# A change to a kernel

A Trainium2 kernel in Tile. Each change is traced through the code before it is run; then its result is given, and at the end why.

## The inputs

From the reference program:

~~~python
D_MODEL = 1024
BATCH = 1
SEQ = 256
DEPTH = 2
PLE_DIM = 256
BLOCK_Q = 128
DIFF_HEADS = 4
DIFF_DK = 64
DIFF_DV = 2 * DIFF_DK
RET_HEADS = 4
RET_DK = 64
RET_DV = 128
RET_CHUNK = 128
FOX_HEADS = 16
FOX_DH = D_MODEL // FOX_HEADS
REL_BUCKETS = 32
REL_MAX_DIST = 128
N_GROUPS = 4
EXPERTS_PER_GROUP = 4
N_EXPERTS = N_GROUPS * EXPERTS_PER_GROUP
TOP_K = 2
D_FF_EXPERT = D_MODEL // 2
DEEPNORM_ALPHA = (2 * DEPTH) ** 0.25
DEEPNORM_BETA = (8 * DEPTH) ** -0.25
LN_EPS = 1e-5
ROPE_BASE = 10000.0
A_QK = DIFF_HEADS * 2 * DIFF_DK
A_V = DIFF_HEADS * DIFF_DV
B_QK = RET_HEADS * RET_DK
B_V = RET_HEADS * RET_DV
EVEN_IN = 2 * A_QK + A_V + 2 * B_QK + 2 * B_V
EVEN_OUT = A_V + B_V
ODD_IN = 3 * FOX_HEADS * FOX_DH + FOX_HEADS
kernel_name = "hybrid_diffattn_retnet_fox_groupmoe"
~~~

The reference program's inputs, by name, type and shape:

~~~text
x: float32 [1, 256, 1024]
p: float32 [2, 1, 256, 256]
rel_bias: float32 [32, 4]
router_w: float32 [1024, 16]
even_w_in: float32 [1, 1024, 3072]
even_w_out: float32 [1, 1024, 1024]
even_lambda: float32 [1, 4, 64]
even_diff_norm: float32 [1, 128]
even_ret_norm: float32 [1, 128]
odd_w_in: float32 [1, 1024, 3088]
odd_b_forget: float32 [1, 16]
odd_w_out: float32 [1, 1024, 1024]
ln_mix_g: float32 [2, 1024]
ln_mix_b: float32 [2, 1024]
ln_ffn_g: float32 [2, 1024]
ln_ffn_b: float32 [2, 1024]
moe_w_gate: float32 [2, 16, 1024, 512]
moe_w_up: float32 [2, 16, 1024, 512]
moe_w_down: float32 [2, 16, 512, 1024]
ple_proj: float32 [2, 256, 1024]
ple_gate: float32 [2, 1024, 1024]
~~~

## The kernel

This version passes the check below. Parts that the changes do not touch are left out, as marked.

~~~python
import math
from contextlib import ExitStack
import numpy as np
import concourse.bass as bass
import concourse.tile as tile
from concourse import mybir
from concourse._compat import with_exitstack
F32 = mybir.dt.float32
FR = mybir.dt.float32r
BF = mybir.dt.bfloat16
F16 = mybir.dt.float16
I32 = mybir.dt.int32
U32 = mybir.dt.uint32
AF = mybir.ActivationFunctionType
OP = mybir.AluOpType
AX = mybir.AxisListType
XSLOT = (0, 1, 4), (3, 0, 4)
D = 1024
S = 256
FF = 512
NE = 16
CAP = 64
ALPHA = 4.0 ** 0.25
EPS = 1e-5
UP = 1024.0
LAM_INIT = 0.8 - 0.6 * math.exp(-0.3 * 0)
NEG = -1e30
DEPTH = 2
NBUF = 18
CUT = 2
NSPL = 4
PPAT = 5
FIXED, LIGHT = 6, 32
UNITS = [(0, 1), (2, 3), (4, 5), (6, 7), (8, 9), (12, 13, 14, 15), (10, 11)]
LAST = len(UNITS) - 1
PLACES = {20: "split", 21: "split", **{j + i: n for j in (14, 37, 58) for i, n in enumerate((0, 1, "late"))}, 79: 0, 22: 2}
EARLY = [("pg", DEPTH - 1, 0, 0), ("pg", DEPTH - 1, 0, 1), ("pg", DEPTH - 1, 1, 0)]
def moe_steps(l):
    def down(p, fh=(0, 1)):
        return [("d", l, e, h) for h in fh for e in UNITS[p]]
    out = []
# ... lines 42 to 61 left out
            def qk(g):
                return [("oqk", g, kh) for kh in range(2)]
            def v(h):
                return [("ov", h, kh) for kh in range(2)]
# ... lines 66 to 70 left out
PLAN = plan()
NCHUNK = len(PLAN)
def stored():
    moe = [(n, l, e, h) for l in range(DEPTH) for e in range(NE) for n in "gud" for h in range(2)]
    return moe + [k for k in PLAN if k not in set(moe)]
STORED = stored()
AT = {k: i for i, k in enumerate(STORED)}
PLACE = {}
# ... lines 79 to 85 left out
    def kn(w, k0, c0, nk=4, nc=512):
        return w[k0 * 128:(k0 + nk) * 128, c0:c0 + nc].reshape(nk, 128, nc).transpose(1, 0, 2)
# ... lines 88 to 108 left out
    def __init__(self, parts):
        self.n = 8 // len(parts)
        self.parts = [t.rearrange("p (k t) -> p k t", k=self.n) for t in parts]
    def __getitem__(self, at):
        p, k, t = at
        i = (k.start if isinstance(k, slice) else k) // self.n
        k = slice(k.start - i * self.n, k.stop - i * self.n) if isinstance(k, slice) else k - i * self.n
        return self.parts[i][p, k, t]
def t5_buckets():
    d = np.maximum(np.arange(256), 1).astype(np.float32)
    large = 16 + (np.log(d / np.float32(16)) / np.float32(math.log(8)) * np.float32(16)).astype(np.int32)
    large = np.minimum(large, 31)
    dist = np.arange(256)
    return np.where(dist < 16, dist, large)
C_ID, C_ONE, C_STR, C_CT, C_ST, C_J, C_STAY = 0, 128, 256, 384, 512, 640, 768
# ... lines 124 to 154 left out
P_MG, P_MB, P_FG, P_FB, P_DG, P_RG, P_BF, P_RW, P_WF, P_END = 0, 16, 32, 48, 64, 65, 66, 67, 323, 579
def params(inp):
    p = np.zeros((128, P_END), np.float32)
    def col(a):
        return a.reshape(2, 8, 128).transpose(2, 0, 1).reshape(128, 16)
# ... lines 160 to 172 left out
def trunk(ctx: ExitStack, tc, w, xT_d, pT_d, prm_d, rows_d, rb_d, cst_d, e_d, dt_d, out):
    nc = tc.nc
    PE, ACT, DVE, POOL = nc.tensor, nc.scalar, nc.vector, nc.gpsimd
    const = ctx.enter_context(tc.tile_pool(name="const", bufs=1))
    big = ctx.enter_context(tc.tile_pool(name="big", bufs=1))
    wp = ctx.enter_context(tc.tile_pool(name="wp", bufs=NBUF * CUT))
    wsp = ctx.enter_context(tc.tile_pool(name="wsp", bufs=NSPL))
    small = ctx.enter_context(tc.tile_pool(name="small", bufs=2))
    psum = ctx.enter_context(tc.tile_pool(name="psum", bufs=4, space=bass.MemoryType.PSUM))
    dram = ctx.enter_context(tc.tile_pool(name="dram", bufs=1, space=bass.MemoryType.DRAM))
    def bank(tag, dt=F32):
        return psum.tile([128, 512], dt, name=tag, tag=tag)
    ahead = {}
    pos = [0]
    def room(n=4):
        return [wp.tile([128, 2048 // CUT], F32, name="wt", tag="wt") for _ in range(n * CUT // 4)]
    def quarters(t):
        return [x[:, j:j + 512] for x in t for j in range(0, x.shape[-1], 512)]
    ranked = {}
    def source(key, c):
        if key[0] in ("g", "u", "d") and key[2] >= FIXED:
            l = key[1]
            of = w[(l * NE + FIXED) * 6:(l + 1) * NE * 6].rearrange("(x j) p c -> x j p c", j=6)
            if callable(ranked[l]):
                ranked[l] = ranked[l]()
            return of[bass.ds(ranked[l][key[2] - FIXED], 1), "gud".index(key[0]) * 2 + key[3], :, c]
        return w[AT[key], :, c]
    def fetch(n=1):
        for _ in range(n):
            i = pos[0]
            if i >= NCHUNK:
                return
            place = PLACE.get(i)
            if place == "split":
                t = [wsp.tile([128, 512], F32, name="wt", tag=g) for g in ("whi", "wlo") for _ in range(2)]
            elif place is None:
                t = room(2 if PLAN[i][0] == "pp" else 4)
            elif place == "late":
                t = [late[0].tile([128, 2048], F32, name="wt", tag="late")]
            else:
                t = [slot(XSLOT[PLAN[i][1]][place], "wt", shape=(128, 2048))]
            c = 0
            for part in t:
                n = part.shape[-1]
                m = 512 if PLAN[i][0] == "d" and PLAN[i][2] in UNITS[LAST] and PLAN[i][3] else n
                for j in range(0, n, m):
                    nc.sync.dma_start(out=part[:, j:j + m], in_=source(PLAN[i], slice(c + j, c + j + m)))
                c += n
            t = quarters(t)
            ahead[PLAN[i]] = t
            pos[0] += 1
    def take(key, drop=True):
        while key not in ahead:
            fetch()
        return ahead.pop(key) if drop else ahead[key]
    late = [None]
    stay = const.tile([128, C_END - C_STAY], F32, name="stay")
    prm = const.tile([128, P_END], F32, name="prm")
    def slot(i, name, dt=F32, shape=(128, 8, S)):
        return big.tile(list(shape), dt, name=name, tag=f"s{i}")
# ... lines 233 to 237 left out
    rb = const.tile([33, 4], F32, name="rb")
    scr = dram.tile([4, 384], F32, name="scr")
# ... lines 240 to 253 left out
    mhalf = const.tile([128, 8], F32, name="mhalf")
    DVE.memset(mhalf, -0.5)
    warm = const.tile([128, 1], F32, name="warm")
    def preload(after=None):
        with tc.issue_after(after.ins) if after else ExitStack():
            ACT.activation(warm, mhalf[:, 0:1], AF.Exp)
    preload()
    def staying(c, n):
        return stay[:, c - C_STAY:c - C_STAY + n]
    slots, i16, w4, sumr = staying(C_SL, 64), staying(C_I16, 16), staying(C_W4, 4), staying(C_R, 96)
    rw = prm[:, P_RW:P_RW + 256].rearrange("p (k e) -> p k e", k=8)
    wf = prm[:, P_WF:P_WF + 256].rearrange("p (k e) -> p k e", k=8)
    identr = const.tile([128, 128], FR, name="identr")
    ident = identr.bitcast(F32)
    sob = const.tile([128, 256], BF, name="sob")
    onesb, strictb = sob[:, 0:128], sob[:, 128:256]
    rc = const.tile([128, 16], F32, name="rc")
    def centred(l):
        t = wsp.tile([128, 512], F32, name="rt", tag="wlo")
# ... lines 273 to 283 left out
    def rsqrt(out_, in_):
        return POOL.tensor_tensor(out_, in_, mhalf[:, 0:in_.shape[-1]], op=OP.pow)
    def split(hi, lo, src, after=None, eng=None, first=None):
        with tc.issue_after(first.ins) if first else ExitStack():
            i = ACT.activation(hi, src, AF.Copy)
        with tc.issue_after(after.ins) if after else ExitStack():
            return i, (eng or DVE).tensor_tensor(lo, src, hi, op=OP.subtract)
    parted, held = {}, []
    def part(key, j, *how):
        if (key, j) not in parted:
            if held and not how:
                how = held.pop(0)
            parted[key, j] = wsplit(take(key, drop=j == 3)[j], *how)
        return parted[key, j]
    def prepare(keys, n=NSPL):
        for i in range(n):
            part(keys[i // 4], i % 4)
    def early(keys, after):
        for key in keys:
            for j in range(4):
                t = wp.tile([128, 2048 // CUT], FR, name="wf", tag="wt")
                hi, lo = t[:, 0:512], t[:, 512:1024]
                after = split(hi, lo, take(key, drop=j == 3)[j], after[1], None, after[0])
                parted[key, j] = hi, lo
        return after
    def wsplit(src, *how):
        hi = wsp.tile([128, 512], FR, name="whi", tag="whi")
        lo = wsp.tile([128, 512], FR, name="wlo", tag="wlo")
        split(hi, lo, src, *how)
        return hi, lo
    def mm3(o, wa, wb, start, stop):
        for i, (p, q) in enumerate(((0, 0), (1, 0), (0, 1))):
            PE.matmul(o, lhsT=wa[p], rhs=wb[q], start=start and i == 0, stop=stop and i == 2, skip_group_check=True)
    def halves(o):
        return [o[:, 0:256], o[:, 256:512]]
    def proj_T(outs, keys, x2, nblk, then={}, first=(0, 2)):
        ws = {}
        for k in range(8):
            ws[k] = part(keys[k // 4], k % 4)
            steps = [(k, b, i) for j in ((0, 1), (2,)) for b in range(nblk) for i in j] if k < 6 else \
                [(kk, b, i) for b in range(nblk) for kk in (6, 7) for i in range(3)] if k == 7 else []
            for kk, b, i in steps:
                m = PE.matmul(outs[b], lhsT=ws[kk][i % 2][:, b * 128:(b + 1) * 128], rhs=x2[i // 2][:, kk, :],
                              start=kk == 0 and b in first and i == 0, stop=kk == 7 and i == 2, skip_group_check=True)
            if k in then:
                then[k]()
        return m
    def proj_tok(banks, keys, x2, then={}):
        for k in range(8):
            w2 = part(keys[k // 4], k % 4)
            for tt in range(2):
                mm3(banks[tt], [t[:, k, tt * 128:(tt + 1) * 128] for t in x2], w2, k == 0, k == 7)
            if k in then:
                then[k]()
    def layer_norm_T(acc, dst, g0, b0, two, n2=None, residual=None, parts=None, copies=None, parting=None):
        st = [small.tile([128, 2, 6], F32, name="lnst") for _ in range(2)]
        pw = []
        m2 = small.tile([128, 2, 2], F32, name="lnmv", bufs=1)
        v2, r2, nm = [small.tile([128, 2], F32, name=n, bufs=1) for n in ("lnve", "lnrs", "lnnm")]
        def bn(tt, nh):
            DVE.bn_stats(st[tt][:, nh, :], acc[tt][nh])
        def stats(tt):
            tt = slice(tt, tt + 1) if tt is not None else slice(0, 2)
            for i in range(tt.start, tt.stop):
                DVE.bn_aggr(m2[:, i, :], st[i])
            i = DVE.tensor_scalar(v2[:, tt], m2[:, tt, 1], EPS / ALPHA ** 2, 1.0 if parts else UP ** -2, op0=OP.add,
                                  op1=OP.mult)
            pw.append(rsqrt(r2[:, tt], v2[:, tt]))
            return i
        def shift(tt):
            DVE.tensor_scalar(nm[:, tt:tt + 1], m2[:, tt, 0:1], r2[:, tt:tt + 1], -1.0, op0=OP.mult, op1=OP.mult)
        def scaled(tt, nh, o, eng):
            if eng is ACT:
                return ACT.activation(o, acc[tt][nh], AF.Identity, bias=nm[:, tt:tt + 1], scale=r2[:, tt:tt + 1])
            return DVE.tensor_scalar(o, acc[tt][nh], m2[:, tt, 0:1], r2[:, tt:tt + 1], op0=OP.subtract, op1=OP.mult)
        def own(tt):
            return [two.tile([128, 512], F32, name="tok", tag=("a", "aT", "sT", "sT")[2 * tt + nh], bufs=1 + tt)
                    for nh in range(2)]
        def scale(tt, tok, engs):
            shift(tt)
            for nh in range(2):
                scaled(tt, nh, tok[nh], engs[nh])
            return tok
        def transposed(src, j):
            pt = bank("w").rearrange("p (b t) -> p b t", b=4)
            for b in range(4):
                PE.transpose(pt[:, b, :], src[j][:, b * 128:(b + 1) * 128], ident)
            return pt
        def turn(tt, tok, j, eng):
            c = slice(tt * 128, (tt + 1) * 128)
            pt = transposed(tok, j)
            for b in range(4):
                k = 4 * j + b
                g, be = prm[:, g0 + k:g0 + k + 1], prm[:, b0 + k:b0 + k + 1]
                if eng is DVE:
                    DVE.tensor_scalar(dst[:, k, c], pt[:, b, :], g, be, op0=OP.mult, op1=OP.add)
                else:
                    ACT.activation(dst[:, k, c], pt[:, b, :], AF.Identity, bias=be, scale=g)
        def turn_parts(tok):
# ... lines 383 to 389 left out
            def evac(k, o):
                g, be = prm[:, g0 + k:g0 + k + 1], prm[:, b0 + k:b0 + k + 1]
                if o is ACT:
                    return ACT.activation((dst if k else parts[0])[:, k, :], pts[k], AF.Identity, bias=be, scale=g)
                return DVE.tensor_scalar(dst[:, k, :], pts[k], g, be, op0=OP.mult, op1=OP.add)
            def low(k, o):
                return o.tensor_tensor(parts[1][:, k, :], dst[:, k, :], parts[0][:, k, :], op=OP.subtract)
# ... lines 397 to 399 left out
            for ks in ((1,), (2, 3), (4, 5), (6, 7)):
                for k in ks:
                    with tc.issue_after(a.ins):
                        a = evac(k, ACT)
                k2 = slice(ks[0], ks[-1] + 1)
                with tc.issue_after(i.ins):
                    i = DVE.tensor_copy(parts[0][:, k2, :], dst[:, k2, :])
                j = low(k2, DVE if ks[0] < 4 else POOL)
# ... lines 408 to 413 left out
        if parts:
            for tt, nh in ((0, 0), (1, 0), (0, 1)):
                bn(tt, nh)
            with tc.issue_after(stats(0).ins):
                bn(1, 1)
            i = stats(1)
            with tc.issue_after(i.ins):
                shift(0)
                DVE.tensor_scalar(*copies[0], 0.5, None, op0=OP.mult)
            toks = [own(tt) for tt in range(2)]
            for nh in range(2):
                for tt, eng in enumerate((ACT, DVE)):
                    i = scaled(tt, nh, toks[tt][nh], eng)
            with tc.issue_after(i.ins):
                DVE.tensor_scalar(*copies[1], 0.5, None, op0=OP.mult)
            for j in range(3):
# ... lines 430 to 435 left out
        z = [two.tile([128, 512], F32, name="tok", tag="sT") for _ in range(2)]
# ... lines 437 to 453 left out
        def upper(tt, tok, nh, after):
            with tc.issue_after(after.ins):
                ACT.activation(n2[0][:, tt, nh * 512:(nh + 1) * 512], tok[nh], AF.Copy)
        def lower(tt, tok, nh, eng):
            c = slice(nh * 512, (nh + 1) * 512)
            return eng.tensor_tensor(n2[1][:, tt, c], tok[nh], n2[0][:, tt, c], op=OP.subtract)
# ... lines 460 to 463 left out
        def finish(after):
            for nh in range(2):
                upper(1, z, nh, after)
            for j in range(2):
                turn(1, z, j, ACT)
            def rest(behind):
                for nh in range(2):
                    with tc.issue_after(behind):
                        i = lower(1, z, nh, DVE)
                return i.ins
            return rest
        return lt, r2[:, 1:2], finish
    def logits_T(w32, xs, tiles=((0, S),)):
        o = bank("w")
        for t0, t1 in tiles:
            for k in range(8):
                for i, x in enumerate(xs):
                    j = k % 4
                    PE.matmul(o[32 * j:32 * j + 32, t0:t1], lhsT=w32[:, k, :], rhs=x[:, k, t0:t1],
                              start=t0 == 0 and k < 4 and i == 0, stop=k > 3 and i == len(xs) - 1,
                              tile_position=(0, 32 * j), skip_group_check=True)
        t = wsp.tile([128, 512], F32, name="lgT", tag="whi")[:, 0:256]
        return t, DVE.tensor_copy(t, o[:, 0:256])
    def even(x2, y2, acc):
        with ExitStack() as es:
            one = es.enter_context(tc.tile_pool(name="ev1", bufs=1))
            two = es.enter_context(tc.tile_pool(name="ev2", bufs=2))
            dt = one.tile([128, 4, 256], F32, name="dt")
            qka = slot(4, "qka")
            qaT, kaT = qka[:, 0:4, :], qka[:, 4:8, :]
            def heads_T(dst, c0, scale):
                keys = [("ein", c0, kh) for kh in range(2)]
                bk = [bank("acc") for _ in range(2)]
                proj_T([o for t in bk for o in halves(t)], keys, x2, 4)
                for i in range(2):
                    ACT.activation(dst[:, 2 * i:2 * i + 2, :].rearrange("p b t -> p (b t)"), bk[i], AF.Copy,
                                   scale=scale)
# ... lines 501 to 519 left out
            def a_scores(h):
                t = two.tile([128, 2, 384], F32, name="t")
# ... lines 522 to 530 left out
                nm = two.tile([128, 2, 2], F32, name="nm")
                DVE.tensor_reduce(nm[:, 1, :], t[:, :, 0:256], axis=AX.X, op=OP.max, negate=True)
                DVE.tensor_reduce(nm[:, 0, :], t[:, :, 256:384], axis=AX.X, op=OP.max, negate=True)
                rs = two.tile([128, 2, 2], F32, name="rs")
# ... lines 535 to 538 left out
                ri = two.tile([128, 2, 2], F32, name="ri", bufs=4)
                DVE.reciprocal(ri, rs)
                co = two.tile([128, 2], F32, name="co")
# ... lines 542 to 553 left out
            def tok(c0, then={}):
                keys = [("ein", c0, kh) for kh in range(2)]
                bk = [bank("acc") for _ in range(2)]
                proj_tok(bk, keys, x2, then)
                return bk
# ... lines 559 to 561 left out
            lsum = one.tile([128, 2], F32, name="lsum")
            lscr = two.tile([128, 2, 384], F32, name="t")[:, 0, 0:64]
# ... lines 564 to 567 left out
            lexp = one.tile([128, 2], F32, name="lexp")
            ACT.activation(lexp, lsum, AF.Exp)
            nlam = one.tile([128, 1], F32, name="nlam")
            DVE.tensor_tensor(nlam, lexp[:, 1:2], lexp[:, 0:1], op=OP.subtract)
            DVE.tensor_scalar(nlam, nlam, LAM_INIT, None, op0=OP.subtract)
            bias = one.tile([128, 4, 384], F32, name="bias")
# ... lines 574 to 613 left out
            sT = one.tile([128, 4, 384], F32, name="sT", tag="bias")
# ... lines 615 to 625 left out
            def pv(src, v, tt, h, o):
                q = slice(h * 128, (h + 1) * 128)
                PE.matmul(o[:, q], lhsT=src[tt], rhs=v[:, 0, q], start=True, stop=tt == 0)
                if tt:
                    PE.matmul(o[:, q], lhsT=src[2], rhs=v[:, 1, q], start=False, stop=True)
            yh, yl = slot(2, "yh", FR), slot(4, "yl", FR)
            y2.extend((yh, yl))
            gs = one.tile([128, 2], F32, name="gs")
            DVE.tensor_scalar(gs[:, 0:1], prm[:, P_DG:P_DG + 1], (1.0 - LAM_INIT) / ALPHA, None, op0=OP.mult)
            DVE.tensor_scalar(gs[:, 1:2], prm[:, P_RG:P_RG + 1], 1.0 / ALPHA, None, op0=OP.mult)
            def to_yT(src, k0, g, tt):
                pt = bank("w").rearrange("p (b t) -> p b t", b=4)
                for h in range(4):
                    PE.transpose(pt[:, h, :], src[:, h * 128:(h + 1) * 128], ident)
                c = slice(tt * 128, (tt + 1) * 128)
                i = ACT.activation(yh[:, k0:k0 + 4, c], pt, AF.Copy, scale=g)
                DVE.scalar_tensor_tensor(yl[:, k0:k0 + 4, c], pt, g, yh[:, k0:k0 + 4, c],
                                         op0=OP.mult, op1=OP.subtract)
                return i
            def a_val(tt):
# ... lines 646 to 648 left out
                ms = two.tile([128, 4], F32, name="ms")
                y = two.tile([128, 512], F32, name="ya", tag="t")
                for h in range(4):
                    ACT.activation(y[:, 0:128], o[:, h * 128:(h + 1) * 128], AF.Square, accum_out=ms[:, h:h + 1])
                ra = two.tile([128, 4], F32, name="ra")
                for h in range(4):
                    DVE.tensor_copy(ra[:, h:h + 1], apT[h][1][:, tt, 0:1])
                v = two.tile([128, 4], F32, name="v")
# ... lines 657 to 659 left out
                sc = two.tile([128, 4], F32, name="sc")
# ... lines 661 to 666 left out
            def b_val(tt):
# ... lines 668 to 670 left out
                st = two.tile([128, 4, 6], F32, name="bst")
                mv = two.tile([128, 4, 2], F32, name="bmv")
# ... lines 673 to 676 left out
                v = two.tile([128, 4], F32, name="bv")
                DVE.tensor_scalar(v, mv[:, :, 1], EPS, None, op0=OP.add)
                sc = two.tile([128, 4], F32, name="bsc")
                rsqrt(sc, v)
                y = two.tile([128, 512], F32, name="ya", tag="t")
# ... lines 682 to 686 left out
            ya = [a_val(tt) for tt in range(2)]
            def between(tt):
                to_yT(ya[tt], 0, gs[:, 0:1], tt)
                b_val(tt)
            gb = tok(2560, {5: lambda: between(0), 6: lambda: between(1)})
            for tt in range(2):
                ACT.activation(sg[:, tt, :], gb[tt], AF.Silu)
            x = whole(x2, (POOL, 0, 2), (POOL, 2, 4), (POOL, 4, 6), (POOL, 6, 8))
            for tt in range(2):
                DVE.tensor_tensor(yb[tt], yb[tt], sg[:, tt, :], op=OP.mult)
            out_proj(0, x, y2, acc, 0, 0)
            for tt in range(2):
                i = to_yT(yb[tt], 4, gs[:, 1:2], tt)
            preload(i)
            out_proj(0, x, y2, acc, 0, 1)
            for nh in range(2):
                out_proj(0, x, y2, acc, 1, nh)
    def whole(x2, *pieces):
        x = Blocks(room())
        for eng, k0, k1 in pieces:
            eng.tensor_tensor(x[:, k0:k1, :], *[t[:, k0:k1, :].bitcast(F32) for t in x2], op=OP.add)
        return x
    def out_proj(l, x, y2, acc, kh, nh, k0=0, k1=4):
        if not acc:
            for tt in range(2):
# ... lines 712 to 718 left out
        for kk in range(k0, k1):
            ws[kk] = part(("wo", l, kh, nh), kk)
            order = [(kk, tt) for tt in range(2)] if not (kh and nh) else \
                [(q, tt) for tt in range(2) for q in range(4)] if kk == 3 else []
            for q, tt in order:
                k = 4 * kh + q
                mm3(acc[tt][nh], [t[:, k, tt * 128:(tt + 1) * 128] for t in y2], ws[q], False, k == 7)
    def odd(x2, x, y2, acc):
        with ExitStack() as es:
            one = es.enter_context(tc.tile_pool(name="od1", bufs=1))
            two = es.enter_context(tc.tile_pool(name="od2", bufs=2))
            mask = one.tile([128, 256], BF, name="mask")
            POOL.memset(mask[:, 0:128], 0.0)
            DVE.tensor_scalar(mask[:, 128:256], strictb, -NEG, None, op0=OP.mult)
            sel = one.tile([96, 16], BF, name="sel")
# ... lines 734 to 736 left out
            def forget():
                pz = bank("w")
                PE.matmul(pz[0:96, 0:256], lhsT=sumr, rhs=zt.pop(), start=True, stop=True)
                bf = prm[0:96, P_BF:P_BF + 1]
                az, mz = [two.tile([128, 384], F32, name="z", tag="p", bufs=4)[0:96, 0:256] for _ in range(2)]
# ... lines 742 to 748 left out
                part = two.tile([128, 384], BF, name="z", tag="p", bufs=4)[0:96, 0:256]
# ... lines 750 to 754 left out
            cum3 = one.tile([96, 256], BF, name="cum3")
            v_sb = {}
            vv = slot(1, "vv", shape=(128, 4, 512))
            yh, yl = slot(2, "yh", FR), slot(4, "yl", FR)
            y2.extend((yh, yl))
            def values(vh):
                keys = [("ov", vh, kh) for kh in range(2)]
                bk = [bank("acc") for _ in range(2)]
                proj_tok(bk, keys, x2)
                v_sb[vh] = vv[:, 2 * vh:2 * vh + 2, :]
                for tt in range(2):
                    ACT.activation(v_sb[vh][:, tt, :], bk[tt], AF.Copy)
            def qk_proj(g, then={}):
                keys = [("oqk", g, kh) for kh in range(2)]
                bk = [bank("acc") for _ in range(2)]
                m = proj_T([o for t in bk for o in halves(t)], keys, x2, 4, then)
                q = two.tile([128, 2, 256], F32, name="qT")
                k = two.tile([128, 2, 256], F32, name="kT")
                ACT.activation(q.rearrange("p b t -> p (b t)"), bk[0], AF.Copy, scale=-0.125)
                ACT.activation(k.rearrange("p b t -> p (b t)"), bk[1], AF.Copy)
                return q, k, m
            def scores(g, b, q, k):
# ... lines 777 to 783 left out
                for i in range(2):
# ... lines 785 to 790 left out
                    nm = two.tile([128, 2], F32, name="nm", bufs=4)
                    p = two.tile([128, 384], F32, name="p", bufs=4)
# ... lines 793 to 795 left out
                    rs = two.tile([128, 2], F32, name="rs", bufs=4)
# ... lines 797 to 799 left out
                    ri = two.tile([128, 2], F32, name="ri", bufs=4)
# ... lines 801 to 805 left out
            def turn(ps):
                for i in range(2):
                    pt = bank("w")
                    p = ps[i]
                    PE.transpose(pt[:, 0:128], p[:, 256:384], ident)
                    PE.transpose(pt[:, 128:256], p[:, 0:128], ident)
                    PE.transpose(pt[:, 256:384], p[:, 128:256], ident)
                    if i:
                        ACT.activation(p, pt[:, 0:384], AF.Copy)
                    else:
                        DVE.tensor_copy(p, pt[:, 0:384])
# ... lines 817 to 830 left out
            def s1(i):
                pr[i] = scores(i // 2, i % 2, *qk[i // 2][:2])
            def t(i):
                turn(pr[i])
            def s2(i):
                values_T(i // 2, i % 2, pr.pop(i))
            def qk_next(g):
                prepare([("oqk", g, kh) for kh in range(2)])
            def v_next(vh):
                prepare([("ov", vh, kh) for kh in range(2)])
            def o_next(kh, nh):
                prepare([("wo", 1, kh, nh)])
            def o(kh, nh, k0, k1):
                out_proj(1, x, y2, acc, kh, nh, k0, k1)
            qk[0] = qk_proj(0, {6: lambda: zt.append(logits_T(wf, [x])[0])})
            v_next(0)
            with tc.issue_after(qk[0][2].ins):
                forget()
            values(0)
            qk_next(1)
            qk[1] = qk_proj(1, {1: lambda: s1(0)})
            v_next(1)
            t(0), s1(1), s2(0)
# ... lines 854 to 874 left out
    def router(l, lt, rstd, finish, keep, residual, two):
# ... lines 876 to 879 left out
        def new(shape, name, dt=F32):
            return small.tile([128] + shape, dt, name=name, bufs=1)
# ... lines 882 to 886 left out
        for tt, t in ((0, lg[:, 0, :]), (1, lq)):
            DVE.tensor_reduce(nm[:, tt:tt + 1], t, axis=AX.X, op=OP.max, negate=True)
            i = ACT.activation(ex[:, tt, :], t, AF.Exp, bias=nm[:, tt:tt + 1], accum_out=rs[:, tt:tt + 1])
        with tc.issue_after(lm.ins):
            residual(3, 8)
        rest = finish(i)
# ... lines 893 to 921 left out
        M = keep.tile([128, 2, 16], BF, name="r_M")
# ... lines 923 to 927 left out
        pm = PE.matmul(pv[:, 1, :], lhsT=strictb, rhs=M[:, 1, :], start=False, stop=True)
        with tc.issue_after(pm.ins):
            residual(12, 16)
        pos = keep.tile([128, 2, 16], F32, name="r_pos")
# ... lines 932 to 935 left out
        NS = NE - FIXED
        tmp = two.tile([128, 512], F32, name="r_tmp", tag="a", bufs=1)
# ... lines 938 to 942 left out
        rank = keep.tile([128, 16], U32, name="r_rank")
        spos = keep.tile([128, 2, 16], F32, name="r_spos")
        def arranged(out, in_):
            DVE.tensor_tensor(prod, perm[:, None].to_broadcast([128, 2, NS, NS]),
                              in_[:, :, None, FIXED:].to_broadcast([128, 2, NS, NS]), op=OP.mult)
            DVE.tensor_reduce(out[:, :, FIXED:], prod, axis=AX.X, op=OP.add)
        def order(behind):
            with tc.issue_after(behind):
                DVE.tensor_copy(load, cnt)
                DVE.scalar_tensor_tensor(key[:, 0, 0:NS], load[:, FIXED:], 16.0, i16[:, 0:NS], op0=OP.mult, op1=OP.subtract)
            DVE.tensor_scalar(key[:, 1, 0:NS], key[:, 0, 0:NS], -1.0, None, op0=OP.mult)
            for i in range(2):
                DVE.max(out=far[:, i, :], in_=key[:, i, 0:NS])
                DVE.max_index(out=rank[:, i * (NS - 4):i * (NS - 4) + 8], in_max=far[:, i, :], in_values=key[:, i, 0:NS])
            ranked[l] = lambda: nc.values_load_multi_w_load_instructions(
                rank[0:1, 0:NS], engines=[mybir.EngineType.SP], min_val=0, max_val=NS - 1,
                skip_runtime_bounds_check_because="indices of the largest of so many")[1]
            DVE.tensor_tensor(perm, i16[:, None, 0:NS].to_broadcast([128, NS, NS]),
                              rank[:, 0:NS, None].to_broadcast([128, NS, NS]), op=OP.is_equal)
            DVE.tensor_copy(spos[:, :, 0:FIXED], pos[:, :, 0:FIXED])
            arranged(spos, pos)
        def later():
# ... lines 965 to 974 left out
            gate = keep.tile([128, 2, 16], F32, name="r_gate")
            DVE.tensor_tensor(gate, eq[:, :, 0, :], eq[:, :, 1, :], op=OP.add)
            sgate = keep.tile([128, 2, 16], F32, name="r_sgate")
# ... lines 978 to 983 left out
            fm = small.tile([1, 16], F32, name="r_fm")
            DVE.tensor_tensor(fm, load[0:1], cap[0:1], op=OP.is_gt)
            fi = keep.tile([1, 1], I32, name="r_fi")
# ... lines 987 to 992 left out
    def moe(l, hT, n2, acc, keep, two, xs, residual, *lt):
# ... lines 994 to 998 left out
            def gather(q):
                sl[q] = two.tile([128, 2, 8 * CAP], F16, name="sel", tag="a" if q else "aT", bufs=1)[:, :, 0:4 * CAP]
                xg[q] = slot(xs, "xg")
                return select(q, sl[q])
            def together(q):
                us = UNITS[2 * q:2 * q + 2]
                return [us[0] + us[1]] if len(us) == 2 and us[1] == (us[0][-1] + 1, us[0][-1] + 2) else us
            def select(q, sel):
                c = 0
                for es in together(q):
                    n, p = len(es), pos if q == 0 else spos
                    s = LIGHT if es in UNITS and n == 4 else CAP
                    for tt in range(2):
                        i = DVE.tensor_tensor(sel[:, tt, c:c + n * s].rearrange("p (e s) -> p e s", e=n),
                                              slots[:, None, 0:s].to_broadcast([128, n, s]),
                                              p[:, tt, es[0]:es[0] + n, None].to_broadcast([128, n, s]), op=OP.is_equal)
                    c += n * s
                return i
            def rows(q, kbs):
                xt, sel = xg[q], sl[q]
                n = 128 * len(UNITS[2 * q:2 * q + 2])
                os = {kb: bank("w").rearrange("p (b s) -> p b s", b=2)[:, :, 0:n] for kb in kbs}
                for tj in ((0, 1, 2), (3,)):
                    for kb, b, i in [(kb, b, i) for kb in kbs for b in range(2) for i in tj]:
                        tt, j, k = i // 2, i % 2, 2 * kb + b
                        PE.matmul(os[kb][:, b, :], lhsT=n2[j][:, tt, k * 128:(k + 1) * 128], rhs=sel[:, tt, 0:n],
                                  start=b == 0 and i == 0, stop=i == 3, skip_group_check=True)
                for kb in kbs:
                    o = os[kb]
                    for b in range(2):
                        k = 2 * kb + b
                        g, be = prm[:, g0 + k:g0 + k + 1], prm[:, b0 + k:b0 + k + 1]
                        if kb % 2:
                            DVE.tensor_scalar(xt[:, k, 0:n], o[:, b, :], g, be, op0=OP.mult, op1=OP.add)
                        else:
                            ACT.activation(xt[:, k, 0:n], o[:, b, :], AF.Identity, bias=be, scale=g)
            def back(q, after=None):
                nonlocal og, sgate, fi
                if q == 0:
                    with tc.issue_after(after):
                        og, sgate, fi = later()
                s32 = two.tile([128, 2, 4 * CAP], F32, name="sel", tag="a", bufs=1)
                select(q, s32)
                o = bank("w").rearrange("p (b t) -> p b t", b=2)
                sg = bank("w")
                us = UNITS[2 * q:2 * q + 2]
                for b in range(len(us)):
                    for tt in range(2):
                        c = slice(b * 128, (b + 1) * 128)
                        PE.transpose(o[:, b, tt * 128:(tt + 1) * 128], s32[:, tt, c], ident)
                        PE.matmul(sg[:, 16 * b:16 * b + 16], lhsT=s32[:, tt, c], rhs=sgate[:, tt, :],
                                  start=tt == 0, stop=tt == 1, skip_group_check=True)
                st = two.tile([128, 2, 256], FR, name="sT")
                DVE.tensor_copy(st[:, 0:len(us)], o[:, 0:len(us)])
                sT[q] = st
                gg = two.tile([128, 2], F32, name="gg")
                if len(together(q)) < len(us):
                    for i in range(2):
                        r, c = slice(64 * i, 64 * i + 64), us[0][i]
                        DVE.tensor_scalar(gg[r], sg[r, c:c + 19:18], 1.0 / ALPHA, None, op0=OP.mult)
                else:
                    for b, es in enumerate(us):
                        n = 128 // len(es)
                        for i, e in enumerate(es):
                            r = slice(n * i, n * i + n)
                            DVE.tensor_scalar(gg[r, b:b + 1], sg[r, 16 * b + e:16 * b + e + 1], 1.0 / ALPHA, None, op0=OP.mult)
                gsl[q] = gg
            def gate_up(p, between, amid=None):
                ps = {}
                for n in ("g", "u"):
                    if n == "u" and between:
                        between()
                    ps[n] = o = bank("w")
                    ws = {}
                    for kh in range(2):
                        for i, e in enumerate(UNITS[p]):
                            ws[i, kh] = take((n, l, e, kh))
                    for k in range(8):
                        if n == "g" and k == 4 and amid:
                            amid()
                        for i in range(len(UNITS[p])):
                            m = 128 // len(UNITS[p])
                            c = (p % 2) * 128 + m * i
                            PE.matmul(o[m * i:m * i + m, :], lhsT=xg[p // 2][:, k, c:c + m],
                                      rhs=ws[i, k // 4][k % 4], start=k == 0, stop=k == 7)
                return ps
            def act(ps):
                a = two.tile([128, FF], F32, name="a", bufs=1)
                ACT.activation(a, ps["g"], AF.Silu)
                DVE.tensor_tensor(a, a, ps["u"], op=OP.mult)
                return a
            def act_T(p, a):
                pt = bank("w")
                for f in range(4):
                    PE.transpose(pt[:, f * 128:(f + 1) * 128], a[:, f * 128:(f + 1) * 128], ident)
                t = two.tile([128, 4, 128], F32, name="aT", bufs=1)
                DVE.tensor_copy(t.rearrange("p f s -> p (f s)"), pt)
                aT[p] = t
            def down(p):
                ws = {}
                for fh in range(2):
                    for i, e in enumerate(UNITS[p]):
                        ws[i, fh] = take(("d", l, e, fh))
                ob = [bank("w") for _ in range(2)]
                steps = [(f, nh, i) for f in range(4) for nh in range(2) for i in range(len(UNITS[p]))]
                m = 128 // len(UNITS[p])
                if p == LAST:
                    steps.sort(key=lambda s: (s[0] // 2, s[2]))
                for f, nh, i in steps:
                            PE.matmul(ob[nh][m * i:m * i + m, :], lhsT=aT[p][:, f, m * i:m * i + m],
                                      rhs=ws[i, f // 2][2 * (f % 2) + nh],
                                      start=f == 0, stop=f == 3)
                y2 = []
                gg = gsl[p // 2][:, p % 2:p % 2 + 1]
                for nh in range(2):
                    yh, yl = [wsp.tile([128, 512], FR, name=n, tag=n) for n in ("whi", "wlo")]
                    with ExitStack() as es:
                        if last:
                            for i in last:
                                es.enter_context(tc.issue_after(i.ins))
                        last[:] = (ACT.activation(yh, ob[nh], AF.Copy, scale=gg),
                                   DVE.scalar_tensor_tensor(yl, ob[nh], gg, yh, op0=OP.mult, op1=OP.subtract))
                    y2.append((yh, yl))
                return y2
            def scatter(p, y2):
                for nh in range(2):
                    for tt in range(2):
                        for i in range(2):
                            j = PE.matmul(acc[tt][nh], lhsT=sT[p // 2][:, p % 2, tt * 128:(tt + 1) * 128],
                                          rhs=y2[nh][i], start=False,
                                          stop=p == LAST and i == 1, skip_group_check=True)
                return j
            def overflow():
                T = two.tile
# ... lines 1133 to 1135 left out
                for j in range(4):
                    o = bank("w").rearrange("p (b t) -> p b t", b=2)
                    hT.append(wsp.tile([128, 2, S], F32, name="ohT", tag="wlo"))
# ... lines 1139 to 1148 left out
                with tc.For_i(0, 4 * NE) as it:
# ... lines 1150 to 1152 left out
                    for j in range(4):
                        gu[j] = wsp.tile([128, 4, 128], F32, name="ow", tag="whi")
# ... lines 1155 to 1162 left out
                    for i in range(2):
                        for k in range(8):
                            PE.matmul(o[:, i * S:(i + 1) * S], lhsT=gu[2 * i + k // 4][:, k % 4, :], rhs=hT[k // 2][:, k % 2, :],
                                      start=i == 0 and k == 0, stop=k == 7, skip_group_check=True)
                    at = T([128, S], F32, name="oa", tag="a", bufs=1)
                    ACT.activation(at, o[:, 0:S], AF.Silu)
                    DVE.tensor_tensor(at, at, o[:, S:2 * S], op=OP.mult)
                    DVE.tensor_tensor(at, at, ob[:, 0:S], op=OP.mult)
                    for nh in range(2):
                        wt = wsp.tile([128, 512], F32, name="ow", tag="whi")
# ... lines 1173 to 1176 left out
            def pp(half, pT, ppT):
                wpp = take(("pp", l, half))
                out = []
                if l == DEPTH - 1:
                    for tt in range(2):
                        pb = bank("w")
                        for k in range(2):
                            PE.matmul(pb, lhsT=pT[:, k, tt * 128:(tt + 1) * 128], rhs=wpp[k], start=k == 0, stop=k == 1)
                        out.append((ppT.rearrange("p (t h q) s -> p t h (q s)", t=2, h=2)[:, tt, half, :], pb))
                    return out
                for kb in (2 * half, 2 * half + 1):
                    pb = bank("w").rearrange("p (b t) -> p b t", b=2)
                    for b in range(2):
                        for k in range(2):
                            c = (2 * kb + b) % 4 * 128
                            PE.matmul(pb[:, b, :], lhsT=wpp[k][:, c:c + 128], rhs=pT[:, k, :],
                                      start=k == 0, stop=k == 1, skip_group_check=True)
                    out.append((ppT[:, 2 * kb:2 * kb + 2, :], pb))
                return out
            def broadcast():
                gb = slot(XSLOT[l][0], "gb", shape=(128, 2, 2, 512))
                for j, p in enumerate((P_FG, P_FB)):
                    for nh in range(2):
                        o = bank("w")
                        for b in range(4):
                            c = p + 8 * l + 4 * nh + b
                            PE.transpose(o[:, b * 128:(b + 1) * 128], prm[:, c:c + 1].to_broadcast([128, 128]), ident)
                        ACT.activation(gb[:, j, nh, :], o, AF.Copy)
                return gb
            gb = None
            chosen = gather(0)
            behind = rest(chosen.ins)
            rows(0, (0, 1))
            order(behind)
            for p in range(len(UNITS)):
                ps = gate_up(p, (lambda: act_T(0, a)) if p == 1 else
                             None if p % 2 else lambda: back(p // 2, chosen.ins),
                             None if p else lambda: rows(0, (2, 3)))
                a = act(ps)
                if p:
                    y2 = down(p - 1)
                    act_T(p, a)
                    scatter(p - 1, y2)
                if p == LAST and l == DEPTH - 1:
                    last[:] = early(EARLY, last)
                if p % 2 and p < LAST:
                    gather(p // 2 + 1)
                    rows(p // 2 + 1, (0, 1))
                    rows(p // 2 + 1, (2, 3))
                if p == 4:
                    fetch(11)
                    rv = nc.values_load(fi, min_val=0, max_val=1)
                    with tc.If(rv > 0):
                        overflow()
                if p == 5 and l + 1 < DEPTH:
                    centred(l + 1)
                if p == 5 and l == DEPTH - 1:
                    gb = broadcast()
                if p == PPAT:
                    pT = slot(XSLOT[l][1], "pT", shape=(128, 2, S))
                    nc.gpsimd.dma_start(out=pT, in_=pT_d[l])
                    ppT = keep.tile([128, 8, S], F32, name="ppT", tag="late")
                    for o in pp(0, pT, ppT):
                        DVE.tensor_scalar(*o, 0.5, None, op0=OP.mult)
            with tc.issue_after(scatter(LAST, down(LAST)).ins):
                return ppT, pp(1, pT, ppT), gb
    def ple(l, h2T, h22, ppT):
        x2 = slot(3, "xh", FR), slot(0, "xl", FR)
        x0 = Blocks(room())
        def gates(nh):
            keys = [("pg", l, nh, kh) for kh in range(2)]
            gb = [bank("acc") for _ in range(2)]
            proj_T([o for t in gb for o in halves(t)], keys, h22, 4)
            return gb
        def mix(g, nh, b):
            blk = slice(4 * nh + b, 4 * nh + b + 2)
            x = x0[:, blk, :]
            ACT.activation(x, g.rearrange("p (b t) -> p b t", b=2), AF.Tanh, scale=0.5)
            DVE.scalar_tensor_tensor(x, x, 1.0, ppT[:, blk, :], op0=OP.add, op1=OP.mult)
            DVE.tensor_tensor(x, x, h2T[:, blk, :], op=OP.add)
            split(*[t[:, blk, :] for t in x2], x)
        for nh, key in ((0, ("pg", l, 1, 0)), (1, ("oqk", 0, 0))):
            gb = gates(nh)
            prepare([key])
            for i, g in enumerate(gb):
                mix(g, nh, 2 * i)
        return x2, x0
    def ple_out(l, toks, after, h22, pp, gb):
# ... lines 1265 to 1267 left out
        def at(ts, tt, nh):
            c = 2 * tt + nh
            m = ts[0].shape[-1] // 512
            return ts[c // m][:, c % m * 512:(c % m + 1) * 512]
        for nh in range(2):
            for tt in range(2):
                o = at(h, tt, nh)
                with tc.issue_after(after.ins):
                    POOL.tensor_tensor(o, toks[tt][nh], gb[:, 0, nh, :], op=OP.mult)
                POOL.tensor_tensor(o, o, gb[:, 1, nh, :], op=OP.add)
        def mix(g, tt, nh, c, eng=DVE):
            x = at(xs, tt, nh)[:, c]
            ACT.activation(x, g, AF.Tanh, scale=0.5)
            DVE.scalar_tensor_tensor(x, x, 1.0, pp[:, tt, nh, c], op0=OP.add, op1=OP.mult)
            eng.tensor_tensor(x, x, at(h, tt, nh)[:, c], op=OP.add)
            nc.sync.dma_start(out=out[tt * 128:(tt + 1) * 128, 512 * nh + c.start:512 * nh + c.stop], in_=x)
        quarter = [slice(0, 256), slice(256, 512)]
        units = [[(tt, slice(0, 512)) for tt in range(2)], [(tt, c) for tt in range(2) for c in quarter]]
        for nh in range(2):
# ... lines 1287 to 1289 left out
            for k in range(8):
# ... lines 1291 to 1295 left out
                for kk, tt, i, j in steps:
                    PE.matmul(gs[j], lhsT=h22[i % 2][:, kk, tt * 128:(tt + 1) * 128], rhs=ws[kk][i // 2][:, units[nh][j][1]],
                              start=kk == 0 and i == 0, stop=kk == 7 and i == 2, skip_group_check=True)
            if nh == 0:
                prepare([("pg", l, 1, 0)])
            for i, (g, u) in enumerate(zip(gs, units[nh])):
                mix(g, u[0], nh, u[1], POOL if nh and i < 2 else DVE)
    x2 = slot(0, "xh", FR), slot(1, "xl", FR)
    for k0, k1 in ((0, 1), (1, 2), (2, 4), (4, 6), (6, 8)):
        split(*[t[:, k0:k1, :] for t in (*x2, x0)])
    for l in range(DEPTH):
        acc, y2 = [], []
        (even if l == 0 else odd)(*((x2,) if l == 0 else (x2, x0)), y2, acc)
        with ExitStack() as es:
            keep = es.enter_context(tc.tile_pool(name=f"mk{l}", bufs=1))
            two = es.enter_context(tc.tile_pool(name=f"mo{l}", bufs=2))
# ... lines 1312 to 1317 left out
            def residual(i0, i1):
                for i in range(i0, i1):
                    tt, k = i // 8, i % 8
                    if len(z2) == tt:
                        z2.append([bank("acc") for _ in range(2)])
                    PE.matmul(z2[tt][k // 4][:, (k % 4) * 128:(k % 4 + 1) * 128],
                              lhsT=hT[:, k, tt * 128:(tt + 1) * 128], rhs=ident, start=k % 4 == 0, stop=False,
                              skip_group_check=True)
# ... lines 1326 to 1330 left out
            toks = layer_norm_T(acc, h2T, P_FG + 8 * l, P_FB + 8 * l, two, parts=h22, copies=copies,
                         parting=lambda j, *how: part(("pg", l, 0, 0), j, *how))
            if l < DEPTH - 1:
                x2, x0 = ple(l, h2T, h22, ppT)
            else:
                ple_out(l, *toks, h22, ppT, gb)
def kernel(**inputs):
# ... lines 1338 to 1354 left out
    args = [nc.dram_tensor(k, v.shape, mybir.dt.from_np(v.dtype), kind="ExternalInput").ap() for k, v in arrays.items()]
    args.append(nc.dram_tensor("out_0_dram", (S, D), F32, kind="ExternalOutput").ap())
    with tile.TileContext(nc) as tc:
        trunk(tc, *args)
    r = run_bass_kernel_spmd(nc, [arrays], core_ids=[0])
    return r.results[0]["out_0_dram"].reshape(1, S, D)
~~~

## The check

Each version is built for the chip and then run in the instruction-level simulator with its race detector on. The run must end, and the outputs must be finite and agree with the reference within bounds. A version can fail by a data race, a semaphore race, a deadlock, NaN or inf, wrong values, a read of memory that it has not written, or a refusal by the build. The simulator fills memory that was never written with NaN and refuses most reads of bytes that still belong to an earlier tile. Tile gives a tile its slot at its first write; tiles of one tag take their slots in the order in which the code first writes them, while other ready work may be reordered; a deadlock over slots is found when the kernel is built.

## Change 1, to the kernel above

~~~diff
--- before.py
+++ after.py
@@ -1063,7 +1063,7 @@
                             r = slice(n * i, n * i + n)
                             DVE.tensor_scalar(gg[r, b:b + 1], sg[r, 16 * b + e:16 * b + e + 1], 1.0 / ALPHA, None, op0=OP.mult)
                 gsl[q] = gg
-            def gate_up(p, between, amid=None):
+            def gate_up(p, between, amid=None, soon=None):
                 ps = {}
                 for n in ("g", "u"):
                     if n == "u" and between:
@@ -1076,6 +1076,8 @@
                     for k in range(8):
                         if n == "g" and k == 4 and amid:
                             amid()
+                        if n == "g" and k == 2 and soon:
+                            soon()
                         for i in range(len(UNITS[p])):
                             m = 128 // len(UNITS[p])
                             c = (p % 2) * 128 + m * i
@@ -1208,15 +1210,16 @@
             behind = rest(chosen.ins)
             rows(0, (0, 1))
             order(behind)
+            y2 = {}
             for p in range(len(UNITS)):
                 ps = gate_up(p, (lambda: act_T(0, a)) if p == 1 else
                              None if p % 2 else lambda: back(p // 2, chosen.ins),
-                             None if p else lambda: rows(0, (2, 3)))
+                             None if p else lambda: rows(0, (2, 3)),
+                             (lambda: scatter(p - 2, y2.pop(p - 2))) if p - 2 in y2 else None)
                 a = act(ps)
                 if p:
-                    y2 = down(p - 1)
+                    y2[p - 1] = down(p - 1)
                     act_T(p, a)
-                    scatter(p - 1, y2)
                 if p == LAST and l == DEPTH - 1:
                     last[:] = early(EARLY, last)
                 if p % 2 and p < LAST:
@@ -1224,6 +1227,7 @@
                     rows(p // 2 + 1, (0, 1))
                     rows(p // 2 + 1, (2, 3))
                 if p == 4:
+                    scatter(3, y2.pop(3))
                     fetch(11)
                     rv = nc.values_load(fi, min_val=0, max_val=1)
                     with tc.If(rv > 0):
@@ -1238,7 +1242,9 @@
                     ppT = keep.tile([128, 8, S], F32, name="ppT", tag="late")
                     for o in pp(0, pT, ppT):
                         DVE.tensor_scalar(*o, 0.5, None, op0=OP.mult)
-            with tc.issue_after(scatter(LAST, down(LAST)).ins):
+            y2[LAST] = down(LAST)
+            scatter(LAST - 1, y2[LAST - 1])
+            with tc.issue_after(scatter(LAST, y2[LAST]).ins):
                 return ppT, pp(1, pT, ppT), gb
     def ple(l, h2T, h22, ppT):
         x2 = slot(3, "xh", FR), slot(0, "xl", FR)
~~~

### Trace

1. The diff, in order.
- `gate_up` gains a parameter `soon=None`.
- At `n == "g" and k == 2` it calls `soon()`, inside the accumulation into one "w" bank.
- `y2 = {}` replaces the per-trip list. The loop passes `(lambda: scatter(p - 2, y2.pop(p - 2))) if p - 2 in y2 else None`, stores `y2[p - 1] = down(p - 1)` and drops the immediate scatter. Touched: wsp tags "whi" and "wlo", `sT` tiles, "acc" banks.
- At `p == 4`, `scatter(3, y2.pop(3))` runs before `fetch(11)` and the `tc.If`.
- After the loop: `down(LAST)`, then `scatter(LAST - 1, ...)`, then `scatter(LAST, ...)` inside `issue_after`.

2. Is each unit scattered exactly once, with its own data? LAST is 6.
- p=0: `y2` is empty, so `soon` is None and nothing is stored.
- p=1: -1 is not a key; `y2[0]` is stored.
- p=2: scatter(0); `y2[1]` is stored.
- p=3: scatter(1); `y2[2]` is stored.
- p=4: scatter(2) in `gate_up`; `y2[3]` is stored, then scatter(3) at the new line.
- p=5: 3 has been popped, so `soon` is None; `y2[4]` is stored.
- p=6: scatter(4); `y2[5]` is stored.
- Tail: `y2[6]`, scatter(5), scatter(6).

Seven scatters, each once and in ascending order. The lambda reads `p` late, but `gate_up` calls it in the same trip. `down` has its own local `y2 = []` and `scatter` takes `y2` as a parameter, so neither sees the dict by accident.

3. Do the positional arguments land where intended? The call gives `p`, `between`, `amid`, `soon` in the signature's order. At p=0 `amid` still runs at k=4 and `soon` is None. The test on `n == "g"` limits `soon` to one call per `gate_up`.

4. Are there enough "whi" and "wlo" slots? `wsp` has `bufs=NSPL`, 4 per tag, and `down` makes two of each: `yh, yl = [wsp.tile(...) ...]` for two `nh`.
- Trip 2: `y2[0]` holds two per tag; scatter(0) comes at k=2 of `gate_up(2)`, ahead of `down(1)`. The peak over these two units is four per tag even if the release is late.
- Trip 4: scatter(2) precedes `down(3)`, and scatter(3) follows in the same trip.
- Trip 6: scatter(4) precedes `down(5)`.
- Tail: `y2[5]` and `y2[6]` are live together, 2 + 2 = 4 per tag, exactly the number of slots.

5. Does anything else in those tags turn the tail into a deadlock? `centred(l + 1)` at p=5 of layer 0 takes one "wlo" tile, `rt`; the lines that use it are partly left out, so its lifetime is unknown. Take the worst case, that it stays live: the last `yl` of `down(6)` then has no free slot until scatter(5) has read `y2[5]`. Scatter(5) needs `y2[5]`, `sT[2]` and the acc banks. On TensorE only the matmuls of `down(6)` stand ahead of it, and they write `ob` from `aT[6]` and the weights, never waiting on the new `yl`. One of the two `ob` banks stays occupied, but scatter(5) allocates no bank. So the slot comes free and the wait ends; no cycle.

6. Do the split weights (`PLACES` 20 and 21) collide? Those two chunks take all four slots of each tag when fetched. `moe_steps` and `plan` are partly left out, so their exact keys are not visible. They are fetched once in each layer. A chunk fetched at index 20 takes its slots before tiles of the same two tags that the code first writes later. If they belong to unit 1's up weights, `gate_up(1)` has consumed them before any `down` tile of that layer exists. Nothing in the moved scatters changes that.

7. Does `sT` run out? `st = two.tile(..., name="sT")` has two slots. `back(q)` runs in the "u" half of `gate_up(2q)`.
- q=2 at p=4 takes the third tile and needs `sT[0]` released: its last reader is scatter(1), now in `gate_up(3)`.
- q=3 at p=6 needs `sT[1]`: its readers are scatter(2) at p=4 and scatter(3) in the new line at p=4.
- Scatter(4), in the "g" half of `gate_up(6)`, and scatter(5) read `sT[2]`; scatter(6) reads `sT[3]`. Two are live.

Each reader is traced before the write that reuses its slot. `gsl` is read only in `down`, whose place in the trip is unchanged.

8. Could the interleaved scatter spoil `gate_up`'s accumulation, or its own? `gate_up` accumulates into `bank("w")`; scatter writes `acc[tt][nh]`, banks of tag "acc". The Trainium skill says a `first_mm` matmul clears written-bits only over its own 2 KiB bank and the quadrants it writes. Scatter uses `start=False` and adds to what `residual` and earlier scatters left; `gate_up`'s `start=k == 0` acts in another bank. The group check is skipped by scatter, and `rows(0, (2, 3))` already enters an open group at k=4 in the same fashion. `stop` remains on `p == LAST and i == 1`, still the final writes of acc.

9. What does `overflow()` meet at p=4? Its body is partly left out. Visible are four "wlo" tiles `ohT` and "whi" tiles `ow` in the loop. If `y2[3]` were still pending, four "wlo" tiles would wait on a scatter placed after the conditional block. The line `scatter(3, y2.pop(3))` stands before it, and scatter(2) ran in `gate_up(4)`, so the dict is empty there. `sT[2]` is still needed later, as it was when scatter(4) followed `down(4)`.

10. Does `early` or `last` build a cycle? In layer 1, at p=6, `last[:] = early(EARLY, last)` chains splits on ACT and DVE, and `down(6)` queues its evacuation behind them. The splits write wp tiles and wait for weight DMAs and weight releases. Scatter(5) releases no wp tile, so moving it past `early` withholds nothing from the splits. Scatter(5) itself waits only on evacuations that came before `early`.

11. Are the results ready for their readers? `pp(1, ...)` is traced under `issue_after` of scatter(6)'s last matmul, and the later norm reads acc after all seven scatters. Per bank the order of additions is unchanged, so rounding is too.

12. Weighing. No fault was found on the printed lines. The riskiest spot is the tail, where eight split tiles fill "whi" and "wlo" completely; it closes because `scatter(LAST - 1, y2[LAST - 1])` depends on nothing that waits for the tiles of `down(LAST)`. The next riskiest is the conditional block, closed by `scatter(3, y2.pop(3))`. The forecast is a pass.

Verdict before the run: it passes the check (chance of passing: 91 in 100).

### Result

The version passed the check. It also gave the right result on a Trainium2 chip.

## Why change 1 passed

A near version deadlocked:

~~~text
DeadlockException: Deadlock detected!
Tile pT_2680 (needed by I-2681, InstDMACopy from kernel.py::1240) is waiting for a slot of tag 's1' of pool 'big' (bufs=1); all of that tag's slots are held by wt_2330.
Tile ohT_2376 (needed by I-2372, BassTileConditionalBlock from kernel.py::1232) is waiting for a slot of tag 'wlo' of pool 'wsp' (bufs=4); only 2 of that tag's slots are held (by wlo_2306, wlo_2310), but this control-flow block can't start until as many are free as its body uses.
[cut]
~~~

From that version to this one:

~~~diff
--- before.py
+++ after.py
@@ -1216,5 +1216,5 @@
                              None if p % 2 else lambda: back(p // 2, chosen.ins),
                              None if p else lambda: rows(0, (2, 3)),
-                             (lambda: scatter(p - 2, y2.pop(p - 2))) if p > 1 else None)
+                             (lambda: scatter(p - 2, y2.pop(p - 2))) if p - 2 in y2 else None)
                 a = act(ps)
                 if p:
@@ -1228,4 +1228,5 @@
                     rows(p // 2 + 1, (2, 3))
                 if p == 4:
+                    scatter(3, y2.pop(3))
                     fetch(11)
                     rv = nc.values_load(fi, min_val=0, max_val=1)
~~~

The easiest place to break was the conditional block at `p == 4`. The body of `overflow()` takes four "wlo" tiles, `hT.append(wsp.tile([128, 2, S], F32, name="ohT", tag="wlo"))` for `j in range(4)`, and that tag has `bufs=NSPL`, 4. By the message, the block cannot start until as many slots are free as its body uses.

In trip 4 `down(3)` makes two `yl` tiles. Their readers are the matmuls of scatter(3). If scatter(3) is traced after the block, those tiles are held while the block waits, and scatter(3) stands behind the block. The near version, which lacked the line and deferred scatter(3) to `gate_up(5)`, shows this: `ohT_2376` waits, "only 2 of that tag's slots are held (by wlo_2306, wlo_2310)". That these two are the `yl` pair of unit 3 is likely; the message gives only tile names. The `pT` wait on tag 's1' is a second report of the same stop; the link between the two is cut.

`scatter(3, y2.pop(3))`, placed before `with tc.If(rv > 0):`, lets both slots come free first. The test `if p - 2 in y2` then keeps trip 5 from popping key 3 again. The rule comes from the message, the counts from the code.

The trace in hindsight. Step 9 decided it: it names the four `ohT` tiles, the pending `y2[3]` and the line that empties the dict before the block. Step 2's schedule recounts to seven scatters, each once and ascending; step 4's tail holds 2 + 2 = 4 tiles per tag. Step 5's worst case for `rt` and step 6's guess about which chunks are split rest on left-out lines; the pass settles that neither blocks the build. Step 9 also rests on a partly omitted body, but its four "wlo" tiles are printed. Step 12 ranked the tail above the conditional block, while the near version's run shows the block to be where a neighbouring form failed.

To carry over. When a consumer is deferred across loop trips, check each control-flow block it now crosses: the slots its body uses of a shared tag must all come free without any reader that stands behind the block.
